# A change to a kernel

A Trainium2 kernel in Tile. Each change is traced through the code before it is run; then its result is given, and at the end why.

## The inputs

From the reference program:

~~~python
D_MODEL = 1024
BATCH = 1
SEQ = 1024
DEPTH = 2
CHUNK = 64
LEFT_CHUNKS = 8
BAND_CHUNKS = LEFT_CHUNKS + 1
BAND = BAND_CHUNKS * CHUNK
HEAD_DIM = 64
MIX_WIDTH = D_MODEL
RWKV_WIDTH = MIX_WIDTH // 2
ATT_WIDTH = MIX_WIDTH - RWKV_WIDTH
RWKV_HEADS = RWKV_WIDTH // HEAD_DIM
ATT_HEADS = ATT_WIDTH // HEAD_DIM
DECAY_LORA = 64
AAA_LORA = 64
GATE_LORA = 128
RWKV_COLS = 3 * RWKV_WIDTH + DECAY_LORA + AAA_LORA + GATE_LORA
IN_COLS = RWKV_COLS + 3 * ATT_WIDTH
MAX_REL = 2 * CHUNK
CONV_WIDTH = 31
D_FF = 4 * D_MODEL
NORM_EPS = 1e-6
LN_EPS = 1e-5
GN_EPS = 64e-5
kernel_name = "rwkv7_chunkattn_conformer_hybrid"
_drawn_inputs = setup_inputs
def setup_inputs(seed: int = 0) -> dict:
    key = jax.random.key(seed)
    ks = jax.random.split(key, 40)
    nrm = lambda i, shape, scale: jax.random.normal(ks[i], shape, jnp.float32) * scale
    gain = lambda i, n: 1.0 + 0.05 * jax.random.normal(ks[i], (n,), jnp.float32)
    return {
        "x": nrm(0, (BATCH, SEQ, D_MODEL), 1.0),
        "l0_norm_mix": gain(1, D_MODEL),
        "l0_w_in": nrm(2, (D_MODEL, IN_COLS), D_MODEL ** -0.5),
        "l0_shift_mu": jax.random.uniform(ks[3], (RWKV_COLS,), jnp.float32),
        "l0_w0": jax.random.uniform(ks[4], (RWKV_WIDTH,), jnp.float32, -6.0, 1.0),
        "l0_w2": nrm(5, (DECAY_LORA, RWKV_WIDTH), DECAY_LORA ** -0.5),
        "l0_a0": nrm(6, (RWKV_WIDTH,), 0.1),
        "l0_a2": nrm(7, (AAA_LORA, RWKV_WIDTH), AAA_LORA ** -0.5),
        "l0_g2": nrm(8, (GATE_LORA, RWKV_WIDTH), GATE_LORA ** -0.5),
        "l0_k_k": 0.85 + nrm(9, (RWKV_WIDTH,), 0.05),
        "l0_k_a": 1.0 + nrm(10, (RWKV_WIDTH,), 0.05),
        "l0_r_k": nrm(11, (RWKV_WIDTH,), 0.1),
        "l0_lnx_w": gain(12, RWKV_WIDTH),
        "l0_lnx_b": nrm(13, (RWKV_WIDTH,), 0.02),
        "l0_rel_bias": nrm(14, (ATT_HEADS, 2 * MAX_REL + 1), 0.5),
        "l0_w_out": nrm(15, (MIX_WIDTH, D_MODEL), MIX_WIDTH ** -0.5),
        "l0_norm_ffn": gain(16, D_MODEL),
        "l0_ffn_up": nrm(17, (D_MODEL, D_FF), D_MODEL ** -0.5),
        "l0_ffn_down": nrm(18, (D_FF, D_MODEL), D_FF ** -0.5),
        "l1_norm_mix": gain(19, D_MODEL),
        "l1_pw1": nrm(20, (D_MODEL, 2 * D_MODEL), D_MODEL ** -0.5),
        "l1_pw1_b": nrm(21, (2 * D_MODEL,), 0.02),
        "l1_dw": nrm(22, (CONV_WIDTH, D_MODEL), CONV_WIDTH ** -0.5),
        "l1_dw_b": nrm(23, (D_MODEL,), 0.02),
        "l1_ln_w": gain(24, D_MODEL),
        "l1_ln_b": nrm(25, (D_MODEL,), 0.02),
        "l1_pw2": nrm(26, (D_MODEL, D_MODEL), D_MODEL ** -0.5),
        "l1_pw2_b": nrm(27, (D_MODEL,), 0.02),
        "l1_norm_ffn": gain(28, D_MODEL),
        "l1_ffn_up": nrm(29, (D_MODEL, D_FF), D_MODEL ** -0.5),
        "l1_ffn_down": nrm(30, (D_FF, D_MODEL), D_FF ** -0.5),
        "final_norm": gain(31, D_MODEL),
    }
def setup_inputs(seed=0):
    import zlib
    import numpy as np
    out = dict(_drawn_inputs(seed))
    spreads = {}
    factors = {'l0_a0': 3.435,
     'l0_k_k': 2.949,
     'l0_lnx_w': 2.683,
     'l0_lnx_b': 6.647,
     'l1_norm_mix': 8.028,
     'l1_pw1_b': 18.493,
     'l1_dw_b': 15.161,
     'l1_ln_b': 7.519,
     'l1_pw2_b': 5.18,
     'l1_ln_w': 3.009}
    for name, (base, spread) in spreads.items():
        noise = np.random.default_rng([zlib.crc32(name.encode()), seed]).standard_normal(out[name].shape)
        drawn = base * np.exp(spread * noise) if base else spread * noise
        out[name] = __import__('jax').numpy.asarray(drawn.astype(out[name].dtype))
    for name, factor in factors.items():
        out[name] = (out[name] * factor).astype(out[name].dtype)
    return out
~~~

## The kernel

This version passes the check below. Parts that the changes do not touch are left out, as marked.

~~~python
import math
from contextlib import ExitStack, contextmanager, nullcontext
import concourse.bass as bass
import concourse.tile as tile
from concourse import mybir
from concourse._compat import with_exitstack
F32 = mybir.dt.float32
F32R = mybir.dt.float32r
AF = mybir.ActivationFunctionType
ALU = mybir.AluOpType
AX = mybir.AxisListType
P = 128
D = 1024
SEQ = 1024
T = 512
KT = 8
KH = 4
C = 64
RT = 256
NCH = RT // C
RW = 512
DFF = 4096
TAPS = 31
EXTW = 767
KEYS = 640
RING = 768
RWKV_TILES = 14
Q0, K0, V0 = 14, 18, 22
VECS = [
# ... lines 30 to 33 left out
VOFF = {}
# ... lines 35 to 38 left out
NVEC = _o
CONSTS = [("ident", 128), ("bones", 128), ("mask", 128), ("xinit", 128), ("scan1", NCH * (C + 1))]
COFF = {}
# ... lines 42 to 45 left out
NCONST = _o
LINE = 32
WARM = 12
SUMS, FIRST = 6, 8
RUN = 6, 12, 6
def whole(n):
    return -(-n // LINE) * LINE
@with_exitstack
def encoder_trunk(ctx: ExitStack, tc: tile.TileContext, x, vecs, consts, ext, w2a2, g2, w_in, w_out,
                  up0, dn0, pw1, pw2, up1, dn1, out):
    nc = tc.nc
    PS = bass.MemoryType.PSUM
    cpool = ctx.enter_context(tc.tile_pool(name="cpool", bufs=1))
    xpool = ctx.enter_context(tc.tile_pool(name="xpool", bufs=8))
    spool = ctx.enter_context(tc.tile_pool(name="spool", bufs=8))
    wpool = ctx.enter_context(tc.tile_pool(name="wpool", bufs=2))
    dpool = ctx.enter_context(tc.tile_pool(name="dpool", bufs=2))
    tiny = ctx.enter_context(tc.tile_pool(name="tiny", bufs=1))
    dram = ctx.enter_context(tc.tile_pool(name="dram", bufs=1, space=bass.MemoryType.DRAM))
    ps = {}
    wide = [False]
    wb = [None]
    extra = [None]
    deferred = []
    def psum(tag):
        return ps[tag].tile([P, T], F32, tag=tag, name=tag)
    @contextmanager
    def banks(**counts):
        with ExitStack() as st:
            for tag, n in counts.items():
                ps[tag] = st.enter_context(tc.tile_pool(name="ps_" + tag, bufs=n, space=PS, reuse_waits="tile"))
            yield
    cst = cpool.tile([P, whole(NCONST)], F32, tag="cst", name="cst")
    inorder = tc.keep_in_program_order
    nc.gpsimd.dma_start(cst[:, 0:P], consts[:, 0:P])
    vec = cpool.tile([P, whole(VOFF["dw"])], F32, tag="vec", name="vec")
    nc.gpsimd.dma_start(vec[:, 0 : VOFF["dw"]], vecs[:, 0 : VOFF["dw"]])
    def con(name, lo=0, n=None):
        n = dict(CONSTS)[name] if n is None else n
        return cst[:, COFF[name] + lo : COFF[name] + lo + n]
    def v(name, j):
        return vec[:, VOFF[name] + j : VOFF[name] + j + 1]
    ident, bones = con("ident"), con("bones")
    ones = cpool.tile([P, P], F32, tag="ones", name="ones")
    nc.vector.memset(ones[:], 1.0)
    small = cpool.tile([P, LINE], F32, tag="small", name="small")
    half, kc = small[:, 0:16], small[:, 16:20]
    c1 = -0.5 * math.exp(-0.5)
    OMM = VOFF["dw"]
    offd = cpool.tile([P, 4, 16], F32, tag="offd", name="offd")
    cent = cpool.tile([P, P], F32, tag="cent", name="cent")
    sfin = cpool.tile([P, 4, C], F32, tag="sfin", name="sfin")
    nc.gpsimd.memset(sfin[:], 0.0)
    pd = [dram.tile([P, SEQ], F32, tag=f"pd{i}", name=f"pd{i}") for i in range(Q0)]
    vd = dram.tile([SEQ, RW], F32, tag="vd", name="vd")
    ph = {i: dram.tile([P, SEQ], F32, tag=f"ph{i}", name=f"ph{i}") for i in range(Q0, V0)}
    pl = {i: dram.tile([P, SEQ], F32, tag=f"pl{i}", name=f"pl{i}") for i in range(Q0, V0)}
    yd = [dram.tile([P, SEQ], F32, tag=f"yd{i}", name=f"yd{i}") for i in range(KT)]
    xd = [[dram.tile([P, T], F32, tag=f"xd{h}_{i}", name=f"xd{h}_{i}") for i in range(KT)] for h in range(2)]
    level = {"run": 10, "support": 1_000_000, "mixer": 2_000_000, "attn": 3_000_000, "dense": 4_000_000, "idle": 9_000_000}
    class At:
        def __init__(self, name):
            self.name = name
        def __enter__(self):
            self.save = tc.cur_priority
            tc.cur_priority = level[self.name]
        def __exit__(self, *a):
            level[self.name] = tc.cur_priority
            tc.cur_priority = self.save
    runs = {"n": 0, "size": 1, "head": None}
    def dense(*a, **k):
        lead = runs["n"] % runs["size"] == 0
        with At("dense" if lead else "run"):
            ins = nc.tensor.matmul(*a, **k)
        if lead:
            runs["head"] = ins
        else:
            tc.add_manual_dep(ins.ins, runs["head"].ins.name,
                              mybir.DependencyInfo(mybir.DependencyClass.NoSync, mybir.DependencyReason.DATA),
                              reason="dense steps in runs")
        runs["n"] += 1
        return ins
    class Visit:
        def __init__(self, ready=None):
            self.last, self.ready = None, ready
        def __call__(self, issue, *a, **k):
            with At("run") if self.last is not None else nullcontext():
                ins = issue(*a, **k)
            if self.last is None and self.ready is not None:
                tc.add_manual_dep(ins.ins, self.ready.ins.name,
                                  mybir.DependencyInfo(mybir.DependencyClass.Sync, mybir.DependencyReason.DATA),
                                  reason="a visit begins when its last bank is free")
            if self.last is not None:
                tc.add_manual_dep(ins.ins, self.last.ins.name,
                                  mybir.DependencyInfo(mybir.DependencyClass.NoSync, mybir.DependencyReason.DATA),
                                  reason="one visit to an array shape")
            self.last = ins
    def run_of(n):
        runs.update(n=0, size=n)
    def boost():
        return At("support")
    def apart(first, second):
        tc.declare_no_dep(second.ins, first.ins, reason="the two halves share no element")
    def tmp(tag="t1"):
        return dpool.tile([P, T], F32, tag=tag, name=tag)
    def split(src, k, scale=None):
        pool = extra[0] if extra[0] is not None and k < 2 else spool
        hi = pool.tile([P, T], F32R, tag="xh", name="xh")
        lo = pool.tile([P, T], F32R, tag="xl", name="xl")
        if scale is None:
            nc.scalar.copy(hi[:], src)
            nc.vector.tensor_tensor(out=lo[:], in0=src, in1=hi[:].bitcast(F32), op=ALU.subtract)
        else:
            nc.scalar.activation(hi[:], src, AF.Copy, scale=scale)
            nc.vector.scalar_tensor_tensor(out=lo[:], in0=src, scalar=scale, in1=hi[:].bitcast(F32),
                                           op0=ALU.mult, op1=ALU.subtract)
        return hi, lo
    def small_vectors():
        inorder(nc.scalar.mul(half[:, 0:4], vec[:, VOFF["w0"] : VOFF["w0"] + 4], 0.5))
        nc.scalar.mul(half[:, 4:8], vec[:, VOFF["a0"] : VOFF["a0"] + 4], 0.5)
        nc.scalar.mul(half[:, 8:12], vec[:, VOFF["k_a"] : VOFF["k_a"] + 4], 0.5)
        nc.vector.tensor_scalar(half[:, 12:16], vec[:, VOFF["k_a"] : VOFF["k_a"] + 4], -0.5, 1.0,
                                op0=ALU.mult, op1=ALU.add)
        nc.vector.tensor_scalar(vec[:, OMM : OMM + 14], vec[:, 0:14], -1.0, 1.0, op0=ALU.mult, op1=ALU.add)
        nc.gpsimd.memset(kc[:, 0:1], 1e-6)
        nc.gpsimd.memset(kc[:, 1:2], 1e-5)
        nc.gpsimd.memset(kc[:, 2:3], 64e-5)
        nc.gpsimd.memset(kc[:, 3:4], c1)
    ALL = slice(0, T)
    class Stat:
        def __init__(self, pool=None, pre="", ps=None):
            self.acc, self.pool, self.pre, self.ps, self.r = None, pool or dpool, pre, ps or "d", None
        def add(self, src, cols=ALL):
            if self.acc is None:
                self.acc = self.pool.tile([P, T], F32, tag=self.pre + "acc", name="acc", bufs=1)
                nc.scalar.activation(self.acc[:], src, AF.Square)
            else:
                sq = self.pool.tile([P, T], F32, tag=self.pre + "t2", name="t2")
                nc.scalar.activation(sq[:, cols], src[:, cols], AF.Square)
                nc.vector.tensor_tensor(out=self.acc[:, cols], in0=self.acc[:, cols], in1=sq[:, cols], op=ALU.add)
        def sums(self, eps_col=0):
            q = psum("o" if wide[0] and self.ps == "d" else self.ps)
            with At("dense") if wide[0] else nullcontext():
                for j in range(4):
                    nc.tensor.matmul(q[:, j : j + 1], self.acc[:, j * P : (j + 1) * P], ones[:, 0:1], start=True, stop=True)
            c = tiny.tile([P, 4], F32, tag="rc", name="rc", bufs=4)
            nc.vector.tensor_scalar(c[:], q[:, 0:4], 1.0 / D, kc[:, eps_col : eps_col + 1], op0=ALU.mult, op1=ALU.add)
            nc.vector.reciprocal(out=c[:], in_=c[:])
            nc.scalar.activation(c[:], c[:], AF.Sqrt)
            self.part = q, c
        def spread(self):
            q, c = self.part
            with At("dense") if wide[0] else nullcontext():
                for j in range(4):
                    nc.tensor.transpose(q[:, j * P : (j + 1) * P], c[:, j : j + 1].to_broadcast([P, P]), ident)
            self.r = self.pool.tile([P, T], F32, tag=self.pre + "rstd", name="rstd", bufs=1)
            nc.scalar.copy(self.r[:], q[:])
        def rstd(self, eps_col=0):
            if self.r is None:
                self.sums(eps_col)
                self.spread()
            return self.r
    def weight_raw(src, n, queue=None):
        raw = wpool.tile([P, KH, P], F32, tag="wr", name="wr", bufs=4)
        (queue or nc.sync.dma_start)(raw[:].rearrange("p a b -> p (a b)").rearrange("p (k n) -> p k n", n=n),
                                     src.rearrange("(k p) n -> p k n", p=P))
        return raw
    def weight_part(src, n, raw=None):
        raw = weight_raw(src, n) if raw is None else raw
        hi = wb[0].tile([P, KH, P], F32R, tag="wh", name="wh")
        lo = wb[0].tile([P, KH, P], F32R, tag="wl", name="wl")
        nc.scalar.copy(hi[:], raw[:])
        nc.vector.tensor_tensor(out=lo[:], in0=raw[:], in1=hi[:].bitcast(F32), op=ALU.subtract)
        return hi, lo
    def weights(w, row0, m):
        return [weight_part(w[row0 + k0 * P : row0 + (k0 + KH) * P, P * m : P * m + P], P) for k0 in range(0, KT, KH)]
    marks = {}
    SPARE = ["d", "d", "a", "a"]
    def gemm(w, row0, mts, rhs, evac, st=None, first=(), taper=False, after=None, halves=False, mark=None):
        mts = list(mts)
        step = 2 if wide[0] else 1
        units = [(mts[i : i + step], ALL) for i in range(0, len(mts), step)]
        late = st if wide[0] and st is not None and st.r is None else None
        if late is not None and len(units) > 2:
            units[2:3] = [([m], ALL) for m in units[2][0]]
        if taper:
            cuts = (slice(0, T // 2), slice(T // 2, T)) if halves else (ALL,)
            units[-1:] = [([m], c) for c in cuts for m in units[-1][0]]
        held, late_m, loaded = [], [], {}
        def tail():
            with boost():
                for m, c in late_m:
                    after(m, c)
            late_m.clear()
        def flush():
            with boost():
                for m, c, q in held:
                    evac(m, q, c)
            held.clear()
        def get(m):
            if m not in loaded:
                loaded[m] = weights(w, row0, m)
            return loaded[m]
        for i, (grp, cols) in enumerate(units):
            with boost():
                ws = [first[i]] if i < len(first) else [get(m) for m in grp]
            qs = [psum(SPARE[i] if first and i < len(SPARE) else "d") for _ in grp]
            for k in range(KT):
                if i == 1 and k == 6 and late is not None:
                    with boost():
                        late.spread()
                    flush()
                if k == KT // 2:
                    while deferred:
                        deferred.pop(0)()
                    if late_m:
                        tail()
                xh, xl = rhs[k]
                for q, parts in zip(qs, ws):
                    hi, lo = (a[:, k % KH, :] for a in parts[k // KH])
                    ins = dense(q[:, cols], hi, xh[:, cols], start=(k == 0), stop=False)
                    if mark is not None and k == 0:
                        marks[mark, grp[0]] = ins
                    dense(q[:, cols], hi, xl[:, cols], start=False, stop=False)
                    dense(q[:, cols], lo, xh[:, cols], start=False, stop=(k == KT - 1))
            held += [(m, cols, q) for m, q in zip(grp, qs)]
            if i == 0 and late is not None:
                with boost():
                    late.sums()
            else:
                flush()
            if after is not None:
                late_m += [(m, cols) for m in grp]
        if late_m:
            deferred.append(tail)
    IN_ORDER = [12, 13] + [t for j in range(4) for t in (j, 4 + j, 8 + j)] + list(range(14, 22))
    def load_x(h, xrp, out=None):
        raws = [xrp.tile([P, KT * P], F32, tag="xr", name="xr", bufs=4) for _ in range(4)]
        def fetch(lo, hi, two=False):
            for t in range(4):
                dst, src = raws[t][:, lo:hi], x[h * T + t * P : h * T + (t + 1) * P, lo:hi]
                if two and t % 2:
                    inorder(nc.scalar.dma_start(dst, src))
                else:
                    nc.sync.dma_start(dst, src)
        first = []
        if h == 0:
# ... lines 293 to 295 left out
            touch = tiny.tile([P, 4], F32, tag="rc", name="rc", bufs=4)
# ... lines 297 to 303 left out
        xs, rhs = [], []
        st = Stat(pool=out, ps="v")
        for k in range(KT):
# ... lines 307 to 309 left out
            if h == 0:
# ... lines 311 to 315 left out
                xt = xpool.tile([P, T], F32, tag="x", name="x")
# ... lines 317 to 321 left out
            else:
                xt = xrp.tile([P, T], F32, tag="xo", name="xo", bufs=2)
# ... lines 324 to 329 left out
    def reload_x(h, lp):
        rhs = []
        with boost():
            for k in range(KT):
                xt = lp.tile([P, T], F32, tag="xo", name="xo", bufs=4)
                nc.sync.dma_start(xt[:], xd[h][k][:])
                rhs.append(split(xt[:], k, v("g0", k)))
        return rhs
    stored = {}
    def behind(ins, other):
        tc.add_manual_dep(ins.ins, other.ins.name,
                          mybir.DependencyInfo(mybir.DependencyClass.NoSync, mybir.DependencyReason.DATA),
                          reason="order on the queue of GpSimd")
    def w_in_gemm(h, rhs, st, first=()):
        def evac(m, q, cols):
            rstd = st.rstd()
            s = tmp("t1")
            if Q0 <= m < K0:
                nc.vector.scalar_tensor_tensor(out=s[:], in0=q[:], scalar=0.125, in1=rstd[:],
                                               op0=ALU.mult, op1=ALU.mult)
            else:
                nc.vector.tensor_tensor(out=s[:], in0=q[:], in1=rstd[:], op=ALU.mult)
            ts = slice(h * T, (h + 1) * T)
            if Q0 <= m < V0:
                hi = tmp("t2")
                nc.scalar.copy(hi[:].bitcast(F32R), s[:])
                nc.vector.tensor_tensor(out=s[:].bitcast(F32R), in0=s[:], in1=hi[:], op=ALU.subtract)
                nc.gpsimd.dma_start(ph[m][:, ts], hi[:])
                stored[h, m] = nc.gpsimd.dma_start(pl[m][:, ts], s[:])
            else:
                stored[h, m] = nc.gpsimd.dma_start(pd[m][:, ts], s[:])
        run_of(RUN[0])
        gemm(w_in, 0, IN_ORDER, rhs, evac, st, first, mark=h)
        run_of(RUN[2])
        qs = [psum(tag) for tag in SPARE]
        for k in range(KT):
            with boost():
                hi, lo = (a[:].rearrange("p a b -> p (a b)")
                          for a in weight_part(w_in[k * P : (k + 1) * P, V0 * P : V0 * P + RW], RW))
            xh, xl = rhs[k]
            for t, q in enumerate(qs):
                ts = slice(t * P, (t + 1) * P)
                dense(q[:], xh[:, ts], hi, start=(k == 0), stop=False)
                dense(q[:], xl[:, ts], hi, start=False, stop=False)
                dense(q[:], xh[:, ts], lo, start=False, stop=(k == KT - 1))
        with boost():
            for t, q in enumerate(qs):
                s = tmp("t1")
                nc.scalar.activation(s[:], q[:], AF.Copy, scale=st.part[1][:, t : t + 1])
                nc.gpsimd.dma_start(vd[h * T + t * P : h * T + (t + 1) * P, :], s[:])
    def rwkv(h, rp, nbuf):
        keep = {}
        for n, w in (("xdt", C), ("wx", C + 1)):
            t = rp.tile([P, whole(NCH * w)], F32, tag=n, name=n)
            t = keep[n] = t[:, 0 : NCH * w].rearrange("p (c t) -> p c t", t=w)
            nc.gpsimd.memset(t, 0.0)
        for i in range(2):
            t = keep["xt", i] = rp.tile([P, NCH, 2, C], F32, tag=f"xt{i}", name=f"xt{i}")
            nc.gpsimd.memset(t[:], 0.0)
        keep["cb"] = psum("c")
        units = []
        for tb in range(2 * h, 2 * h + 2):
            units += rwkv_block(tb, rp, nbuf, keep)
        n = len(units)
        for i in range(n + 2):
            gens = []
# ... lines 396 to 407 left out
    def rwkv_block(tb, rp, nbuf, keep):
        t0 = tb * RT
        lora_in = {}
        def e(tag="e", bufs=6):
            return rp.tile([P, RT], F32, tag=tag, name=tag, bufs=bufs)
        def load_p(ct):
            t = rp.tile([P, whole(RT + 1)], F32, tag="pt", name="pt", bufs=2)
            if tb == 0:
                nc.vector.memset(t[:, 0:1], 0.0)
                nc.sync.dma_start(t[:, 1 : RT + 1], pd[ct][:, 0:RT])
            else:
                nc.sync.dma_start(t[:, 0 : RT + 1], pd[ct][:, t0 - 1 : t0 + RT])
            return t
        def mix(ct, dst):
            t = load_p(ct)
            d = e()
            nc.scalar.activation(d[:], t[:, 1 : RT + 1], AF.Copy, scale=vec[:, OMM + ct : OMM + ct + 1])
            nc.vector.scalar_tensor_tensor(out=dst, in0=t[:, 0:RT], scalar=v("mu", ct), in1=d[:],
                                           op0=ALU.mult, op1=ALU.add)
        def bank():
            return psum("w")
        def rbank():
            return bank()[:, 0:RT]
        def vbank():
            return psum("v")[:, 0:RT]
        def head_sums(q, src):
            for b in range(RT // P):
                nc.tensor.matmul(q[:, 2 * b : 2 * b + 2], src[:, b * P : (b + 1) * P], bones[:, 0 : C + 1 : C],
                                 start=True, stop=True)
            return tiny.tile([P, 4], F32, tag="hs", name="hs", bufs=3)
        def head_spread(q, r, wide):
            nc.scalar.copy(wide[:].rearrange("p (h c) -> p h c", c=C), r[:].unsqueeze(2).to_broadcast([P, 4, C]))
            for b in range(RT // P):
                nc.tensor.transpose(q[:, b * P : (b + 1) * P], wide[:, b * P : (b + 1) * P], ident)
        def shared():
# ... lines 443 to 445 left out
            sg = rp.tile([P, RT], F32, tag="sg", name="sg", bufs=2)
# ... lines 447 to 450 left out
            for i, s in enumerate((slice(0, C), slice(C, P))):
                o = slice(C - C * i, P - C * i)
                st = lora_in[i] = rp.tile([P, RT], F32R, tag=f"xl{i}", name=f"xl{i}", bufs=1)
                nc.scalar.copy(st[s, :], xwa[s, :])
                nc.vector.tensor_tensor(out=st[o, :], in0=xwa[s, :], in1=st[s, :].bitcast(F32), op=ALU.subtract)
        def prep(hp, u):
# ... lines 457 to 464 left out
            vp = rp.tile([P, RT], F32, tag="vp", name="vp", bufs=nbuf - 1)
# ... lines 466 to 479 left out
            dx = rp.tile([P, whole(NCH * (C + 1))], F32, tag="dx", name="dx", bufs=1)
# ... lines 481 to 485 left out
            dc = tiny.tile([P, NCH], F32, tag="dc", name="dc", bufs=3)
# ... lines 487 to 501 left out
            ar = rp.tile([P, NCH, 2 * C], F32, tag="ar", name="ar", bufs=nbuf)
# ... lines 503 to 507 left out
            bk = rp.tile([P, NCH, 2 * C], F32, tag="bk", name="bk", bufs=nbuf - 1)
# ... lines 509 to 525 left out
            bv = rp.tile([P, RT], F32, tag="bv", name="bv", bufs=nbuf)
            freed = nc.vector.tensor_tensor(out=bv[:], in0=bps, in1=vp[:], op=ALU.mult)
            yield
            g = rp.tile([P, NCH, 2, 2, C], F32, tag="g", name="g", bufs=nbuf)
# ... lines 530 to 543 left out
            msc = dram.tile([2, 16, 16, 16], F32, tag=f"msc{tb}{hp}", name="msc")
# ... lines 545 to 549 left out
            nb = rp.tile([P, 16 * 16], F32, tag="nb", name="nb", bufs=nbuf - 1)
# ... lines 551 to 556 left out
        def invert(u):
            hp, g, nb = u["hp"], u["g"], u["nb"]
            xi = rp.tile([P, 4, 16], F32, tag="xi", name="xi", bufs=1)
# ... lines 560 to 562 left out
            fold = rp.tile([P, 8, 16], F32, tag="pr", name="fold", bufs=1)
# ... lines 564 to 566 left out
            if u["n"] > 0:
                tc.add_manual_dep(first.ins, keep["step", u["n"] - 1].ins.name if u["n"] == 1 else keep["end", u["n"] - 2].ins.name,
# ... lines 569 to 572 left out
            for r in range(8):
                n = 2 * r + 2
                pr = rp.tile([P, 2, 4, 16], F32, tag="pr", name="pr", bufs=1)
# ... lines 576 to 582 left out
            xsc = dram.tile([2, 16, 16, 16], F32, tag=f"xsc{tb}{hp}", name="xsc")
# ... lines 584 to 604 left out
            at = rp.tile([P, RT], F32, tag="at", name="at", bufs=1)
# ... lines 606 to 622 left out
        def stacks(u):
            bk, vp = u["bk"], u["vp"]
            bkt = rp.tile([P, NCH, 2, C], F32, tag="bkt", name="bkt", bufs=nbuf - 1)
            vs = rp.tile([P, 2, 2, NCH, C], F32, tag="vs", name="vs", bufs=nbuf - 1)
# ... lines 627 to 642 left out
        def late(u):
            g, ar, hp = u["g"], u["ar"], u["hp"]
            for hd in range(2):
                s = slice(64 * hd, 64 * hd + 64)
                nc.scalar.copy(g[s, :, 0, hd, :], ar[s, :, 0:C])
        def chain(u):
# ... lines 649 to 657 left out
            for c in range(NCH):
                nc.tensor.matmul(zp, g[:, c, 0, :, :].rearrange("p h t -> p (h t)"), sv[:, :, c, :], start=True, stop=True)
                zs = rp.tile([P, C], F32, tag="zs", name="zs", bufs=2)
# ... lines 661 to 665 left out
                sd = rp.tile([P, C], F32, tag="sd", name="sd", bufs=1)
# ... lines 667 to 688 left out
            u["y"] = y
        def finish(u):
            hp, yc, bv = u["hp"], u["y"], u["bv"]
            sq = e("e3", 2)
            nc.scalar.activation(sq[:], yc[:], AF.Square)
            vq = keep["cb"][:, RT : 2 * RT]
            rs = head_sums(vq, sq)
            nc.scalar.activation(rs[:], vq[:, 0:4], AF.Sqrt, bias=kc[:, 2:3], scale=1.0 / C)
            nc.vector.reciprocal(out=rs[:], in_=rs[:])
            yield
            head_spread(vq, rs, e("e3", 2))
            nc.vector.scalar_tensor_tensor(out=yc[:], in0=yc[:], scalar=v("lnx_w", hp), in1=vq,
                                           op0=ALU.mult, op1=ALU.mult)
            nc.vector.scalar_tensor_tensor(out=yc[:], in0=yc[:], scalar=v("lnx_b", hp), in1=bv[:],
                                           op0=ALU.add, op1=ALU.add)
            gp = keep["cb"][:, RT : 2 * RT]
            nc.tensor.matmul(gp, g2s[:, P * hp : P * hp + P], lora_in["sg"][:], start=True, stop=True)
            keep["end", u["n"]] = nc.vector.tensor_tensor(out=yc[:], in0=yc[:], in1=gp, op=ALU.mult)
            nc.gpsimd.dma_start(yd[hp][:, t0 : t0 + RT], yc[:])
        def stage2(u):
            yield from stacks(u)
            yield from invert(u)
            late(u)
        def stage3(u):
            yield from chain(u)
            yield from finish(u)
# ... lines 715 to 719 left out
    def attention(h, ap):
        ql = ap.tile([P, 2, P], F32, tag="ql", name="ql")
        nc.gpsimd.memset(ql[C:P, 0, :], 0.0)
        nc.gpsimd.memset(ql[0:C, 1, :], 0.0)
        for hp in range(4):
            kk = ap.tile([P, 2, RING], F32, tag="kk", name="kk", bufs=1)
            heads = lambda a: a.rearrange("(hd p) t -> p hd t", p=C)
            def load_keys(j, n):
                at = slice(j * P % RING, j * P % RING + n * P)
                src = slice(j * P, (j + n) * P)
                for hd, s in enumerate((slice(0, C), slice(C, P))):
                    o = slice(C - C * hd, P - C * hd)
                    nc.sync.dma_start(kk[s, hd, at], ph[K0 + hp][s, src])
                    nc.sync.dma_start(kk[o, hd, at], pl[K0 + hp][s, src])
            vts = {}
            def keys(j):
                vt = ap.tile([P, P], F32, tag="vt", name="vt", bufs=6)
                nc.sync.dma_start(vt[:], vd[j * P : (j + 1) * P, hp * P : (hp + 1) * P])
                vts[j] = vt
            bias = []
            for hd in range(2):
                b = ap.tile([P, KEYS], F32, tag=f"bias{hd}", name=f"bias{hd}")
# ... lines 742 to 747 left out
            for qi in range(4):
                p = 4 * h + qi
                k0 = max(0, p - 4)
                qq = ap.tile([P, 2, P], F32, tag="qq", name="qq", bufs=2)
# ... lines 752 to 766 left out
                for hd in range(2):
                    pt = ap.tile([P, KEYS], F32, tag="pt", name="pt", bufs=3)
                    st = tiny.tile([P, 8], F32, tag="st", name="st", bufs=4)
# ... lines 770 to 789 left out
                for hd in range(2):
                    pT = ap.tile([P, KEYS], F32, tag="pt", name="pT", bufs=3)
                    for j0 in range(0, nkt, 4):
# ... lines 793 to 796 left out
                        nc.scalar.copy(pT[:, j0 * P : (j0 + n) * P], q[:, 0 : n * P])
                    pts.append(pT)
                ob = psum("a")
                visit = Visit()
                for j in reversed(range(nkt)):
                    for hd in (1, 0):
                        cs = slice(hd * C, hd * C + C)
                        visit(nc.tensor.matmul, ob[cs, 0:P], vts[k0 + j][:, cs], pts[hd][:, j * P : (j + 1) * P],
                              start=(j == nkt - 1), stop=(j == 0))
                yo = ap.tile([P, P], F32, tag="yo", name="yo", bufs=1)
                nc.vector.tensor_copy(yo[:], ob[:, 0:P])
                nc.gpsimd.dma_start(yd[4 + hp][:, p * P : (p + 1) * P], yo[:])
    def fetch_x(h):
        xs = []
        for k in range(KT):
            t = xpool.tile([P, T], F32, tag="x", name="x")
            nc.sync.dma_start(t[:], xd[h][k][:])
            xs.append(t)
        return xs
    def stash_x(h, xs):
        for k in range(KT):
            nc.gpsimd.dma_start(xd[h][k][:], xs[k][:])
    def residual_gemm(w, row0, rhs, xs, bias=None, last=None, taper=False, after=None, halves=False):
        def evac(m, q, cols):
            if bias is None:
                nc.vector.tensor_tensor(out=xs[m][:, cols], in0=q[:, cols], in1=xs[m][:, cols], op=ALU.add)
            else:
                nc.vector.scalar_tensor_tensor(out=xs[m][:], in0=q[:], scalar=v(bias, m), in1=xs[m][:],
                                               op0=ALU.add, op1=ALU.add)
            if last is not None:
                last(m, cols)
        gemm(w, row0, range(KT), rhs, evac, taper=taper, after=after, halves=halves)
    def norm_collect(xs, gname):
        st = Stat()
        rhs = [None] * KT
        def last(m, cols):
            if gname is not None:
                rhs[m] = split(xs[m][:], m, v(gname, m))
            st.add(xs[m][:], cols)
        return st, rhs, last
    def mixer_out(h, xs, mp):
        with boost():
            rhs = []
            for k in range(KT):
                t = mp.tile([P, T], F32, tag="mh", name="mh")
                nc.sync.dma_start(t[:], yd[k][:, h * T : (h + 1) * T])
                rhs.append(split(t[:], k))
        st, nrhs, last = norm_collect(xs, "g1")
        residual_gemm(w_out, 0, rhs, xs, last=last)
        return nrhs, st
    def ffn(xs, rhs, rst, up, dn, mp, nxt, out_to=None, late=None):
        st, nrhs, last = norm_collect(xs, nxt)
        if out_to is not None:
            out_to.st = st
        groups = DFF // D
        mids = [[None] * KT for _ in range(groups)]
        ahead = 2 if wide[0] else 0
        def evac(m, q, cols):
            rstd = rst.rstd()
            t = tmp("t1")
            nc.vector.scalar_tensor_tensor(out=t[:], in0=q[:], scalar=0.0, in1=rstd[:], op0=ALU.max, op1=ALU.mult)
            sq = tmp("t2")
            nc.scalar.activation(sq[:], t[:], AF.Square)
            hi = mp.tile([P, T], F32R, tag="mh", name="mh")
            nc.scalar.activation(hi[:], t[:], AF.Square)
            lo = mp.tile([P, T], F32R, tag="ml", name="ml")
            nc.vector.tensor_tensor(out=lo[:], in0=sq[:], in1=hi[:].bitcast(F32), op=ALU.subtract)
            mids[m // KT][m % KT] = (hi, lo)
        done = 0
        for grp in range(groups):
            end = grp == groups - 1
            if late is not None and end:
                with At("mixer"):
                    late()
            upto = min((grp + 1) * KT + ahead, DFF // P)
            gemm(up, 0, range(done, upto), rhs, evac, rst)
            done = upto
            residual_gemm(dn, grp * D, mids[grp], xs, last=last if end else None, taper=end and nxt is None,
                          after=out_to.add if end and out_to is not None else None,
                          halves=out_to is not None and out_to.final)
        return nrhs, st
    def glu(h, rhs, st, up):
        us = [None] * KT
        hold = {}
        def evac(m, q, cols):
# ... lines 882 to 886 left out
            else:
# ... lines 888 to 891 left out
                u = up.tile([P, T + TAPS - 1], F32, tag="u", name="u", bufs=8)
# ... lines 893 to 900 left out
    def conv(us, up):
        cs = []
        acc = up.tile([P, T], F32, tag="cmean", name="cmean", bufs=1)
        for j in range(KT):
            c = up.tile([P, T], F32, tag="cv", name="cv", bufs=8)
# ... lines 906 to 913 left out
            else:
                nc.vector.tensor_tensor(out=acc[:], in0=acc[:], in1=c[:], op=ALU.add)
            cs.append(c)
        return cs, acc
    def conv_norm(cs, acc, up):
        mp = psum("w")
        with At("dense"):
            nc.tensor.matmul(mp[:], ones[:], acc[:], start=True, stop=True)
        st = Stat(up, "c", "w")
        for j in range(KT):
            nc.vector.scalar_tensor_tensor(out=cs[j][:], in0=mp[:], scalar=-1.0 / D, in1=cs[j][:],
                                           op0=ALU.mult, op1=ALU.add)
            st.add(cs[j][:])
        rs = st.rstd(1)
        for j in range(KT):
            nc.vector.scalar_tensor_tensor(out=cs[j][:], in0=cs[j][:], scalar=v("ln_w", j), in1=rs[:],
                                           op0=ALU.mult, op1=ALU.mult)
            nc.scalar.activation(cs[j][:], cs[j][:], AF.Silu, bias=v("ln_b", j))
    def pw2_block(cs, xs):
        with boost():
            rhs = [split(cs[k][:], k) for k in range(KT)]
        st, nrhs, last = norm_collect(xs, "g3")
        residual_gemm(pw2, 0, rhs, xs, bias="pw2_b", last=last)
        return nrhs, st
    class Out:
        def __init__(self, h, xs, op, final):
            self.h, self.xs, self.op, self.final, self.st = h, xs, op, final, None
            self.o = [None] * 8
            self.r = tiny.tile([P, 4], F32, tag="orst", name="orst", bufs=2)
        def add(self, m, cols):
            n = tmp("t1")
            nc.scalar.activation(n[:, cols], self.xs[m][:, cols], AF.Copy, scale=v("gf", m))
            q = psum("o")
            c2, j = divmod(m, 4)
            ts = range(cols.start // P, cols.stop // P)
            for t in ts:
                with At("dense"):
                    nc.tensor.transpose(q[:, t * P : (t + 1) * P], n[:, t * P : (t + 1) * P], ident)
            for t in ts:
                if self.o[4 * c2 + t] is None:
                    self.o[4 * c2 + t] = self.op.tile([P, T + TAPS - 1], F32, tag="u", name="u", bufs=8)
                dst, src = self.o[4 * c2 + t][:, j * P : (j + 1) * P], q[:, t * P : (t + 1) * P]
                if t % 2:
                    nc.vector.tensor_copy(dst, src)
                else:
                    nc.scalar.copy(dst, src)
            if self.final and m == KT - 1:
                self.write(ts)
        def finish(self):
            with boost():
                self.write(range(4))
        def write(self, ts):
            q = psum("o")
            for t in ts:
                with At("dense"):
                    nc.tensor.matmul(q[:, t : t + 1], self.st.acc[:, t * P : (t + 1) * P], ones[:, 0:1], start=True, stop=True)
            w = slice(ts[0], ts[-1] + 1)
            r = self.r
            nc.scalar.activation(r[:, w], q[:, w], AF.Sqrt, bias=kc[:, 0:1], scale=1.0 / D)
            nc.vector.reciprocal(out=r[:, w], in_=r[:, w])
            for c2 in range(2):
                for t in ts:
                    rows = slice(self.h * T + t * P, self.h * T + (t + 1) * P)
                    o = self.o[4 * c2 + t][:, 0:T]
                    if t % 2:
                        nc.scalar.activation(o, o, AF.Copy, scale=r[:, t : t + 1])
                    else:
                        nc.vector.tensor_scalar(o, o, r[:, t : t + 1], None, op0=ALU.mult)
                    nc.sync.dma_start(out[rows, c2 * T : (c2 + 1) * T], o)
    with banks(d=2, w=2, v=1, c=1, a=2), tc.tile_pool(name="lop", bufs=1) as lop, tc.tile_pool(name="wp1", bufs=4) as wb[0]:
        lora = [lop.tile([P, RW], F32R, tag=f"lora{i}", name=f"lora{i}") for i in range(4)]
        for i in range(2):
            nc.gpsimd.memset(lora[2 + i][C - C * i : P - C * i, :].bitcast(F32), 0.0)
        g2s = lop.tile([P, RW], F32, tag="g2s", name="g2s")
        with At("idle"):
            q = psum("v")
            for i in range(WARM):
                nc.tensor.matmul(q[:, 0:P], ones[:], ones[:], start=True, stop=True)
        bs = ExitStack()
        bp = bs.enter_context(tc.tile_pool(name="bp", bufs=1, reuse_waits="tile"))
        with tc.tile_pool(name="xrp", bufs=4, reuse_waits="tile") as xrp:
            with boost():
                xa, ra, sa, first = load_x(0, xrp)
            w_in_gemm(0, ra, sa, first)
            with At("mixer"):
                sb = load_x(1, xrp, bp)[2]
                with tc.issue_after(marks[0, IN_ORDER[SUMS]].ins):
                    sb.sums()
                with tc.issue_after(marks[0, IN_ORDER[SUMS + 2]].ins):
                    sb.spread()
                for i, s in enumerate((slice(0, C), slice(C, P))):
                    raw = xrp.tile([P, RW], F32, tag=f"lr{i}", name="lr", bufs=1)
                    for half_ in (slice(0, C), slice(C, P)):
                        behind(nc.gpsimd.dma_start(raw[half_, :], w2a2[s, :]), stored[0, IN_ORDER[0]])
                    nc.scalar.copy(lora[i][:], raw[:])
                    nc.vector.tensor_tensor(out=lora[2 + i][s, :], in0=raw[s, :], in1=lora[i][s, :].bitcast(F32), op=ALU.subtract)
                behind(nc.gpsimd.dma_start(g2s[:], g2), stored[0, IN_ORDER[2]])
# ... lines 1011 to 1015 left out
            es = xrp.tile([8, KT * P], F32, tag="xr", name="es", bufs=4)
            nc.sync.dma_start(es[:, 0:EXTW], ext)
            rows = dram.tile([8, EXTW], F32, tag="rows", name="rows")
            nc.sync.dma_start(rows[:], es[:, 0:EXTW])
            extd = []
            for i in range(8):
                t = dram.tile([P, EXTW + 1], F32, tag=f"ext{i}", name=f"ext{i}")
                row = rows[i : i + 1, :]
                behind(nc.gpsimd.dma_start(t[:, 0:EXTW], bass.AP(tensor=row.tensor, offset=row.offset, ap=[[0, P], [1, EXTW]])),
                       stored[0, Q0 + i])
                extd.append(t)
        with ExitStack() as es:
            rp, ap, lp = (es.enter_context(tc.tile_pool(name=n, bufs=1, reuse_waits="tile")) for n in ("rp", "ap", "lp"))
            with At("mixer"):
                rwkv(0, rp, 3)
            with At("attn"):
                attention(0, ap)
            w_in_gemm(1, reload_x(1, lp), sb)
        bs.close()
        with tc.tile_pool(name="mp", bufs=8, reuse_waits="tile") as mp, tc.tile_pool(name="rp2", bufs=1, reuse_waits="tile") as rp, tc.tile_pool(name="ap2", bufs=1, reuse_waits="tile") as ap:
            with At("mixer"):
                rwkv(1, rp, 2)
            with At("attn"):
                attention(1, ap)
            run_of(RUN[1])
            r, s = mixer_out(0, xa, mp)
            r, s = ffn(xa, r, s, up0, dn0, mp, "g2")
            stash_x(0, xa)
    wide[0] = True
    run_of(1)
    with banks(d=5, w=1, o=2), tc.tile_pool(name="wp2", bufs=8, reuse_waits="tile") as wb[0], tc.tile_pool(name="mp2", bufs=10, reuse_waits="tile") as mp, tc.tile_pool(name="sx", bufs=4, reuse_waits="tile") as extra[0], tc.tile_pool(name="up", bufs=1, reuse_waits="tile") as up:
        dwt = up.tile([P, KT * TAPS], F32, tag="dwt", name="dwt")
        nc.scalar.dma_start(dwt[:], vecs[:, VOFF["dw"] : NVEC])
        halo = up.tile([P, KT, TAPS - 1], F32, tag="halo", name="halo")
        nc.gpsimd.memset(halo[:], 0.0)
        us = glu(0, r, s, up)
        with At("mixer"):
            ca, sca = conv(us, up)
        with boost():
            xb = fetch_x(1)
        r, s = mixer_out(1, xb, mp)
        r, s = ffn(xb, r, s, up0, dn0, mp, "g2", late=lambda: conv_norm(ca, sca, up))
        stash_x(1, xb)
        us = glu(1, r, s, up)
        with boost():
            xa = fetch_x(0)
        r, s = pw2_block(ca, xa)
        with At("mixer"):
            cb, scb = conv(us, up)
        o = Out(0, xa, up, False)
        ffn(xa, r, s, up1, dn1, mp, None, o, late=lambda: conv_norm(cb, scb, up))
        deferred.append(o.finish)
        with boost():
            xb = fetch_x(1)
        r, s = pw2_block(cb, xb)
        ffn(xb, r, s, up1, dn1, mp, None, Out(1, xb, up, True))
        deferred.pop()()
_INS = ["x", "vecs", "consts", "ext", "w2a2", "g2", "w_in", "w_out", "up0", "dn0", "pw1", "pw2", "up1", "dn1"]
_OUTS = [((1024, 1024), "float32")]
def _layout(i):
    import numpy as np
    f = lambda n: np.asarray(i[n])
    cols = lambda a: a.reshape(-1, P).T
    src = {
        "mu": f("l0_shift_mu"), "w0": f("l0_w0"), "a0": f("l0_a0"), "k_k": f("l0_k_k"), "k_a": f("l0_k_a"),
        "r_k": f("l0_r_k"), "lnx_w": f("l0_lnx_w"), "lnx_b": f("l0_lnx_b"), "g0": f("l0_norm_mix"),
        "g1": f("l0_norm_ffn"), "g2": f("l1_norm_mix"), "g3": f("l1_norm_ffn"), "gf": f("final_norm"),
        "pw1_b": f("l1_pw1_b"), "dw_b": f("l1_dw_b"), "ln_w": f("l1_ln_w"), "ln_b": f("l1_ln_b"),
        "pw2_b": f("l1_pw2_b"),
    }
    parts = [cols(src[n]) for n, _ in VECS if n != "dw"]
# ... lines 1087 to 1110 left out
def kernel(**inputs):
# ... lines 1112 to 1119 left out
    for name in _INS:
        a = _np.ascontiguousarray(data[name])
        arrays[f"in_{name}_dram"] = a
        args.append(nc.dram_tensor(f"in_{name}_dram", a.shape, _mybir.dt.from_np(a.dtype), kind="ExternalInput").ap())
    for i, (shape, dtype) in enumerate(_OUTS):
        dt = _mybir.dt.from_np(_np.dtype(dtype))
        args.append(nc.dram_tensor(f"out_{i}_dram", shape, dt, kind="ExternalOutput").ap())
# ... lines 1127 to 1131 left out
~~~

## The check

Each version is built for the chip and then run in the instruction-level simulator with its race detector on. The run must end, and the outputs must be finite and agree with the reference within bounds. A version can fail by a data race, a semaphore race, a deadlock, NaN or inf, wrong values, a read of memory that it has not written, or a refusal by the build. The simulator fills memory that was never written with NaN and refuses most reads of bytes that still belong to an earlier tile. Tile gives a tile its slot at its first write; tiles of one tag take their slots in the order in which the code first writes them, while other ready work may be reordered; a deadlock over slots is found when the kernel is built.

## Change 1, to the kernel above

~~~diff
--- before.py
+++ after.py
@@ -361,7 +361,7 @@
         run_of(RUN[0])
         gemm(w_in, 0, IN_ORDER, rhs, evac, st, first, mark=h)
         run_of(RUN[2])
-        qs = [psum(tag) for tag in SPARE]
+        qs = [psum(tag) for tag in (SPARE if h == 0 else ("d", "d", "v", "c"))]
         for k in range(KT):
             with boost():
                 hi, lo = (a[:].rearrange("p a b -> p (a b)")
@@ -826,13 +826,18 @@
             if last is not None:
                 last(m, cols)
         gemm(w, row0, range(KT), rhs, evac, taper=taper, after=after, halves=halves)
-    def norm_collect(xs, gname):
+    def norm_collect(xs, gname, final=False):
         st = Stat()
         rhs = [None] * KT
         def last(m, cols):
             if gname is not None:
                 rhs[m] = split(xs[m][:], m, v(gname, m))
-            st.add(xs[m][:], cols)
+            if final and m == KT - 1:
+                sq = tmp("t2")
+                nc.vector.tensor_tensor(out=sq[:, cols], in0=xs[m][:, cols], in1=xs[m][:, cols], op=ALU.mult)
+                st.rest = sq
+            else:
+                st.add(xs[m][:], cols)
         return st, rhs, last
     def mixer_out(h, xs, mp):
         with boost():
@@ -845,7 +850,7 @@
         residual_gemm(w_out, 0, rhs, xs, last=last)
         return nrhs, st
     def ffn(xs, rhs, rst, up, dn, mp, nxt, out_to=None, late=None):
-        st, nrhs, last = norm_collect(xs, nxt)
+        st, nrhs, last = norm_collect(xs, nxt, out_to is not None and out_to.final)
         if out_to is not None:
             out_to.st = st
         groups = DFF // D
@@ -949,14 +954,14 @@
             for t in ts:
                 with At("dense"):
                     nc.tensor.transpose(q[:, t * P : (t + 1) * P], n[:, t * P : (t + 1) * P], ident)
+            pair = []
             for t in ts:
                 if self.o[4 * c2 + t] is None:
                     self.o[4 * c2 + t] = self.op.tile([P, T + TAPS - 1], F32, tag="u", name="u", bufs=8)
                 dst, src = self.o[4 * c2 + t][:, j * P : (j + 1) * P], q[:, t * P : (t + 1) * P]
-                if t % 2:
-                    nc.vector.tensor_copy(dst, src)
-                else:
-                    nc.scalar.copy(dst, src)
+                pair.append(nc.vector.tensor_copy(dst, src) if t % 2 else nc.scalar.copy(dst, src))
+            for a, b in zip(pair, pair[1:]):
+                apart(a, b)
             if self.final and m == KT - 1:
                 self.write(ts)
         def finish(self):
@@ -964,9 +969,12 @@
                 self.write(range(4))
         def write(self, ts):
             q = psum("o")
-            for t in ts:
-                with At("dense"):
-                    nc.tensor.matmul(q[:, t : t + 1], self.st.acc[:, t * P : (t + 1) * P], ones[:, 0:1], start=True, stop=True)
+            parts = [self.st.acc] + ([self.st.rest] if self.final else [])
+            for i, part in enumerate(parts):
+                for t in ts:
+                    with At("dense"):
+                        nc.tensor.matmul(q[:, t : t + 1], part[:, t * P : (t + 1) * P], ones[:, 0:1],
+                                         start=(i == 0 and t == ts[0]), stop=(i == len(parts) - 1))
             w = slice(ts[0], ts[-1] + 1)
             r = self.r
             nc.scalar.activation(r[:, w], q[:, w], AF.Sqrt, bias=kc[:, 0:1], scale=1.0 / D)
@@ -1043,7 +1051,7 @@
             stash_x(0, xa)
     wide[0] = True
     run_of(1)
-    with banks(d=5, w=1, o=2), tc.tile_pool(name="wp2", bufs=8, reuse_waits="tile") as wb[0], tc.tile_pool(name="mp2", bufs=10, reuse_waits="tile") as mp, tc.tile_pool(name="sx", bufs=4, reuse_waits="tile") as extra[0], tc.tile_pool(name="up", bufs=1, reuse_waits="tile") as up:
+    with banks(d=5, w=1, o=2), tc.tile_pool(name="up", bufs=1, reuse_waits="tile") as up, tc.tile_pool(name="mp2", bufs=10, reuse_waits="tile") as mp, tc.tile_pool(name="sx", bufs=4, reuse_waits="tile") as extra[0], tc.tile_pool(name="wp2", bufs=8, reuse_waits="tile") as wb[0]:
         dwt = up.tile([P, KT * TAPS], F32, tag="dwt", name="dwt")
         nc.scalar.dma_start(dwt[:], vecs[:, VOFF["dw"] : NVEC])
         halo = up.tile([P, KT, TAPS - 1], F32, tag="halo", name="halo")
~~~

### Trace

1. The hunks, in order.
- H1, `w_in_gemm`: for h == 1 the four value accumulators take PSUM tags d, d, v, c in place of d, d, a, a.
- H2, `norm_collect`: with `final`, tile m = 7 is squared on VectorE into a `t2` tile (dpool, bufs 2) kept as `st.rest`, and is not added to `acc`.
- H3, `ffn`: passes `out_to.final` on.
- H4, `Out.add`: `apart(a, b)` between neighbouring copies out of one PSUM tile of tag o.
- H5, `Out.write`: column sums accumulate over `acc` and `rest`, with new `start` and `stop` flags.
- H6: the second phase opens its SBUF pools in the order up, mp2, sx, wp2.

2. H1, tags d and v. The banks are `d=2, w=2, v=1, c=1, a=2`, 8 in all, and no pool grows. The k = 0 trip writes all four `qs`, so two d, one v and one c are live together until the k = 7 trip and the four evacuations. Two d tiles fit `d=2`; the earlier d tiles of `gemm` were flushed before. For v, `sb` used `psum("v")` in `sums` and `spread`, and its last reader is `nc.scalar.copy(self.r[:], q[:])`, traced before. The later evacuation reads `st.part[1]`, which is the SBUF tile `c`. The `vbank()` tiles of `rwkv(0)` are written earlier in code order and need only half-0 data. The printed lines of rwkv(0) read nothing that `w_in_gemm(1)` writes, so v comes free.

3. H1, tag c. `keep["cb"] = psum("c")` is one tile for the whole of `rwkv(0)`, read last in the final `finish` (`in1=gp`). The fourth accumulator of `w_in_gemm(1)` is first written after it in code order, so it waits for the end of `rwkv(0)`. Does that close a cycle? The waiting group holds d, d, possibly v, `wh`/`wl` slots and the `xh`/`xl` tiles of `reload_x`. rwkv uses w, v, c and its own pool rp. Its v tiles precede the accumulator's in tag order. Then `rwkv(1)` takes c after the evacuation at t = 3, which needs only `t1`. The chain rwkv(0), value GEMM, rwkv(1) is linear. Parts of rwkv, prep, chain and stacks are left out; the printed lines show serialisation and no cycle.

4. H2 and H3, which call is final. `Out(0, xa, up, False)` is not; `Out(1, xb, up, True)` is. In the last `ffn`, grp = 3 gives `taper=True`, `halves=True`, step 2. The units become ([0,1],ALL), ([2,3],ALL), ([4,5],ALL), ([6],0:256), ([7],0:256), ([6],256:512), ([7],256:512). `last(7, cols)` runs twice, each time with a new `t2` tile written only on `cols`.

5. Does `write` read the `rest` that holds its columns? `after(m, c)` runs from `tail()` at `k == KT // 2` of the next unit.
- Unit 4 ([7],0:256) flushes at its end: `st.rest` = sqA, columns 0:256.
- Unit 5, k = 4: `add(7, 0:256)` calls `write(range(0,2))` and reads sqA[:, 0:128] and [:, 128:256]. Both are written.
- Unit 5's flush adds m = 6 on 256:512 through `st.add`, with another `t2` tile in the second slot.
- Unit 6's flush sets `st.rest` = sqB, columns 256:512. sqA's readers are already traced, so its slot is released.
- The deferred tail runs `add(7, 256:512)`, `ts` = 2, 3, and reads sqB[:, 256:512].

`acc` was written whole at m = 0 and holds m = 0..6 on each half before its `write`. No unwritten byte is read, and the tensor_tensor with two SBUF fp32 inputs from partition 0 is legal on VectorE.

6. H5, the flags. The Trainium skill, "PSUM — Partial Sum Buffer", states that a first matmul clears the written-bits of the whole bank on the quadrants it writes, and that a later matmul without the flag overwrites where the bit is clear and adds where it is set. It also states that matmuls start and complete in program order.
- Final, `ts` = 0, 1: (i=0,t=0) has start, clears the bank on all 128 partitions and writes column 0. (0,1) finds its bit clear and overwrites column 1. (1,0) and (1,1) add `rest`. The sums cover all eight tiles.
- Final, `ts` = 2, 3: a new `psum("o")`, start on t = 2, the same pattern.
- Non-final, `range(4)`: start on t = 0; columns 1, 2, 3 overwrite on cleared bits.

The groups use disjoint columns and one start, which is the idiom the page lists as working. It depends on t = ts[0] issuing first. All the matmuls write the same tile and are traced in that order under rising "dense" priority. The values come out right under that order.

7. H4, what the copies touch. `q = psum("o")` is [128, 512] fp32, 2 KiB per partition: exactly one bank. The transposes fill columns t·128 to (t+1)·128. With `cols` = ALL the copies are:
- t = 0, ScalarE reads columns 0:128
- t = 1, VectorE reads 128:256
- t = 2, ScalarE reads 256:384
- t = 3, VectorE reads 384:512

Every copy spans 128 partitions, so all four quadrants of that bank. The destinations `self.o[4 * c2 + t]` are four different SBUF tiles, so they never depended on each other's data. The only wait between neighbours was the same-bank serialisation that Tile adds between two engines on one PSUM tile.

8. What does `apart` leave? `tc.declare_no_dep(second.ins, first.ins, ...)` removes the edge for the pairs (0,1), (1,2), (2,3), and each pair is one ScalarE and one VectorE read. The pair (0,3) keeps its edge, and (0,2) and (1,3) share an engine. Copies 0 and 1 now wait only for the transposes into the bank and for their destination slots. No printed line puts a semaphore between them. The same PSUM page states that two engines on one bank and quadrant collide even when both read and even at disjoint columns, ScalarE read against VectorE read included. The reason string, "share no element", is about addresses, while the rule is about banks. The first case is `Out(0).add(0, ALL)`, run from `tail()` in unit 1 of the last `residual_gemm` for half 0. It recurs for every m, and for the pairs (0,1) and (2,3) in the halved units. This is an unordered bank conflict.

9. H6. The same pools with the same tags and bufs open in another order, so the total is unchanged and only addresses move. All four have `reuse_waits="tile"`. `dwt` and `halo` now land on bytes of first-phase pools, and each is written (DMA, memset) before the printed code reads it. `extra[0]` and `wb[0]` are bound before `glu` runs. No fault shows in the printed lines.

10. Weighing. H1 risks a slot deadlock at build, but steps 2 and 3 found a linear chain. H2, H3 and H5 read written bytes and give right sums. H6 moves addresses only. H4 removes the ordering between ScalarE and VectorE reads of one PSUM bank at every call of `Out.add`, and the lack of ordering holds on every schedule. The forecast is that the build succeeds and the race detector reports a PSUM bank conflict at the first `Out.add`, in the half-0 output stage.

Verdict before the run: it fails with a data race (chance of passing: 17 in 100).

### Result

The version failed with a data race.

~~~text
PsumBankConflict: PSUM bank conflict (core 0): Activation READ(o_20768) and the earlier DVE READ(o_20768) both use PSUM bank 6, partitions 0-31, and nothing orders them: the earlier instruction is DVE instruction #3243 and engine Activation is only synchronized with DVE instructions through #3238.
Prior Instruction I-20776 : DVE TensorCopy wait:S[PE_49]>=9314 out=[dt.float32@u_20775_set:[[542, 128], [1, 128]]] in=[dt.float32@o_20768_set+128:[[512, 128], [1, 128]]]  update:S[DVE_49]++1
Current Instruction I-20774 : ACT TensorCopy wait:S[PE_49]>=9314 out=[dt.float32@u_20773_set:[[542, 128], [1, 128]]] in=[dt.float32@o_20768_set:[[512, 128], [1, 128]]]  update:S[Activation_49]++1
~~~

## Trying a fix

Steps 7 and 8 found it. ACT I-20774 is copy t = 0 and DVE I-20776 copy t = 1 of tile o_20768, bank 6. Both wait only for PE_49 >= 9314, and `apart(a, b)` dropped their order. Tile's own edge must return; every pair shares that bank.

~~~diff
--- before.py
+++ after.py
@@ -961,6 +961,4 @@
                 dst, src = self.o[4 * c2 + t][:, j * P : (j + 1) * P], q[:, t * P : (t + 1) * P]
                 pair.append(nc.vector.tensor_copy(dst, src) if t % 2 else nc.scalar.copy(dst, src))
-            for a, b in zip(pair, pair[1:]):
-                apart(a, b)
             if self.final and m == KT - 1:
                 self.write(ts)
~~~

Without the two lines Tile again orders each ScalarE copy against its VectorE neighbour on the bank, as in the passing kernel. No tile or slot count changes. The run had already built and reached `Out.add`, so the other pool orders and tags held that far. Left untested are the column sums in `write`, whose single `start` must issue first, and the final `rest` tile. Steps 5 and 6 support both, so passing is likely. Chance of passing: 86 in 100.

The patched version stopped with an error in the simulator.

~~~text
RuntimeError: I-21158: start=False matmul into o_21156 outside an open accumulation group in that PSUM bank (none started, already stopped, or the data belongs to another group): missing start=True?
~~~

### A second try, on top of the first

The first fault is gone; the build and simulation now get past the copies to one that it hid, in `write`. I-21158 comes two numbers after its tile o_21156, which fits the second matmul, t = 1. The likely place is `Out(0)`'s `finish`: there `parts` is only `acc`, so t = 0 has start and, by `stop=(i == len(parts) - 1)`, stop as well. Its group closes, and t = 1 with start=False is outside any group. Step 6 weighed the written-bits and not the stop. A repair must open and close one group per column, adding `rest` before the next column's start clears the bank's bits. The loops therefore swap, and `Visit` fixes that order on TensorE.

~~~diff
--- before.py
+++ after.py
@@ -969,9 +969,10 @@
             q = psum("o")
             parts = [self.st.acc] + ([self.st.rest] if self.final else [])
-            for i, part in enumerate(parts):
-                for t in ts:
+            visit = Visit()
+            for t in ts:
+                for i, part in enumerate(parts):
                     with At("dense"):
-                        nc.tensor.matmul(q[:, t : t + 1], part[:, t * P : (t + 1) * P], ones[:, 0:1],
-                                         start=(i == 0 and t == ts[0]), stop=(i == len(parts) - 1))
+                        visit(nc.tensor.matmul, q[:, t : t + 1], part[:, t * P : (t + 1) * P], ones[:, 0:1],
+                              start=(i == 0), stop=(i == len(parts) - 1))
             w = slice(ts[0], ts[-1] + 1)
             r = self.r
~~~

For half 0 every column has start and stop in one matmul, as before the change. For half 1 each column starts on `acc` and stops on `rest` before the next start; that start clears bits, and finished data stays. `Visit` adds edges in code order only, so no cycle is expected, and no tile is added. The final half's `rest` tiles have not yet been simulated, and the new priority may move other work. Both risks look small. Chance of passing: 88 in 100.

The patched version passed the check.

The run confirms both repairs in the simulator; it was not run on a chip. The patch cures the faults but gives up the copy overlap and the single `start`. The second try's "A repair must open and close one group per column" is too strong: one group over all columns, started by the first matmul and stopped by the last, also fits the message and the PSUM page if that order is kept. The first try's "Tile's own edge must return" is too strong as well: with all copies of one tile on one engine, no two engines would read its bank. `Visit` orders half 0's columns more than needed. Naming `Out(0)`'s `finish` was inference.

## Why change 1 failed

The deciding rule comes from the Trainium skill, "PSUM — Partial Sum Buffer": two engines on one bank and quadrant at the same time collide, reads at disjoint columns included. The same alternating copies stand in the original kernel. There Tile's ordering of two engines on one bank protects them, since nothing declares it away.

The second fault has another rule. The simulator keeps an accumulation group per bank and quadrant: for the matmuls of `write`, one without start must fall in an open group, and stop closes it. With one part, `stop=(i == len(parts) - 1)` is true from the first column on. By the same page a stop has no observable effect on hardware, so this fault is one of the simulator's check alone, provided that the matmul with start issues first. The second try's flags answer that check; on a chip the earlier flags would give the same sums in that order. Before the change each column had start and stop in its own matmul.

On a chip the results would be at risk whenever the copies' reads overlap, which one shared wait makes likely: that page reports status 1004 and mostly wrong data for colliding readers (not run on a chip).

The trace in hindsight. Step 8 decided the first fault, on the bank counted in step 7, and both hold.

Step 6 missed the second. It traced the written-bits and never followed `stop`. In the non-final case the first column already closes the group. In the final case (1,0) closes it, and by the same rule (1,1) would fall outside. Step 10's "give right sums" therefore did not hold in the check.

Step 8's "(0,3) keeps its edge" and step 6's issue order under "dense" priority were guesses about the builder. Steps 2 and 3 rested partly on left-out lines of rwkv, prep, chain and stacks.

The build found no slot deadlock over d, d, v, c. The patched version keeps those tags, `st.rest` and the pool order, so those doubts close for the simulator. It does not keep the single `start`, so step 6's reading of that is not tested by the pass.

To carry over. When a change declares two instructions independent, check whether they run on different engines and touch one PSUM bank and quadrant. Disjoint columns and read-only access do not make such a pair safe when nothing else orders it. When a change rewrites `start` and `stop`, follow both flags through every call, the one with a single part included.
